# A change to a kernel

A Trainium2 kernel in raw Bass. Each change is traced through the code before it is run; then its result is given, and at the end why.

## The inputs

From the reference program:

~~~python
D_MODEL = 1024
BATCH = 1
SEQ = 256
DEPTH = 2
DEC_BATCH = 8
DEC_SEQ = 4
PAST_LEN = 1024
PAGE_SIZE = 128
N_EVEN = (DEPTH + 1) // 2
N_ODD = DEPTH // 2
H_A = 8
D_A = 64
Q_BLOCK = 128
MIX_A = H_A * D_A
H_B = 4
DK_B = 128
DV_B = 128
CONV_W = 4
DELTA_CHUNK = 64
CONV_DIM = H_B * (2 * DK_B + DV_B)
MIX_B = H_B * DV_B
MIX_EVEN = MIX_A + MIX_B
EVEN_WIDTHS = (MIX_A, MIX_A, MIX_A, H_A, CONV_DIM, H_B, H_B, MIX_B)
EVEN_PROJ = MIX_A * 3 + H_A + CONV_DIM + 2 * H_B + MIX_B
D_C = 2 * D_MODEL
H_C = 8
GD_C = D_C // H_C
CHUNK_C = 128
N_GROUPS = 4
EXPERTS_PER_GROUP = 8
N_EXPERTS = N_GROUPS * EXPERTS_PER_GROUP
TOP_K_INNER = 2
D_EXPERT = 256
EPS = 1e-6
kernel_name = 'fox_deltanet_gmlp_hmoe_step'
~~~

The reference program's inputs, by name, type and shape:

~~~text
x_prompt: float32 [1, 256, 1024]
x_sample: float32 [8, 4, 1024]
cache_k: float32 [1, 80, 128, 8, 64]
cache_v: float32 [1, 80, 128, 8, 64]
cache_logf: float32 [1, 80, 128, 8]
state_delta: float32 [1, 8, 4, 128, 128]
state_conv: float32 [1, 8, 3, 1536]
page_table: int32 [8, 8]
norm_mix: float32 [2, 1024]
norm_ffn: float32 [2, 1024]
norm_final: float32 [1024]
w_in_even: float32 [1, 1024, 3600]
w_out_even: float32 [1, 1024, 1024]
fox_forget_bias: float32 [1, 8]
dn_conv_w: float32 [1, 4, 1536]
dn_a_log: float32 [1, 4]
dn_dt_bias: float32 [1, 4]
dn_norm_w: float32 [1, 128]
w_in_odd: float32 [1, 1024, 4096]
gm_ln_w: float32 [1, 2048]
gm_ln_b: float32 [1, 2048]
gm_spatial_w: float32 [1, 8, 128, 128]
gm_spatial_b: float32 [1, 8, 128]
w_out_odd: float32 [1, 2048, 1024]
moe_router_group: float32 [2, 1024, 4]
moe_router_expert: float32 [2, 1024, 32]
moe_w_gate: float32 [2, 32, 1024, 256]
moe_w_up: float32 [2, 32, 1024, 256]
moe_w_down: float32 [2, 32, 256, 1024]
~~~

## The kernel

This version passes the check below. Parts that the changes do not touch are left out, as marked.

~~~python
from contextlib import ExitStack
import concourse.bass as bass
from concourse import mybir
F32 = mybir.dt.float32
I32 = mybir.dt.int32
ALU = mybir.AluOpType
ACT = mybir.ActivationFunctionType
AX = mybir.AxisListType
P = 128
D = 1024
KD = D // P
TP, NB, QS = 256, 8, 4
# ... lines 13 to 18 left out
NPAGE, PG = 8, 128
# ... lines 20 to 25 left out
NG, EG = 4, 8
NE = NG * EG
DE = 256
FT = DE // P
EC = 32
CS = 2 * EC
QE = P // EC
# ... lines 33 to 36 left out
NQ = NE // QE
# ... lines 38 to 40 left out
MSLOTS, RSLOTS = 3 * QE, 18
UNIT = 2048
EVEN_UNITS, ODD_UNITS, MOE_UNITS = 18, 24, MSLOTS * NQ
X_TURN = 2
X_EXPERT = QE * X_TURN + QE - 1
SWAPPABLE = QE * X_TURN
# ... lines 47 to 58 stand in the diff
  x_new ws_loaded ws_ps ws_done   gm_v_ps gm_v gm_u_ps gm_u gm_sum gm_sq
 gm_m_ps gm_m gm_t_ps gm_t gm_o_ps rl_ps rl_sb rt_e4x rt_exp2 rt_oh rank_ps flag_ready meta_rdy
 p_rdy p_chain pw_rdy spb_ps spb_act spb_dve g_ps xgd xga gu_ps silu act t_ps at_ev dn_ps y_ev o_ps xadd
 hot_ps hot_act hot_dve wd_half dn_half_ps
 rr_done  out_misc dve_chain act_chain pool_chain """.split()
class Named(dict):
    __getattr__ = dict.__getitem__
def build(nc, t):
    ctx = ExitStack()
    with ctx:
        def sb(name, shape, dt=F32):
            return ctx.enter_context(nc.sbuf_tensor(name, shape, dt))
        s = Named({n: ctx.enter_context(nc.semaphore(n)) for n in SEMS})
        s_w = [ctx.enter_context(nc.semaphore(f"w_slot{i}")) for i in range(RSLOTS)]
# ... lines 73 to 79 left out
        ring = arena[:, 0:RSLOTS * UNIT].rearrange("p (s n) -> p s n", s=RSLOTS)
        work = arena[:, SLOTS * UNIT:]
        vquad = ring[:, 0:SLOTS, :].rearrange("p (q b) (j c) -> p q b j c", b=4, j=4)
# ... lines 83 to 92 left out
        esr = sb("esr", [P, NE])
        osel = sb("osel", [P, EC + 1])
        fold = sb("fold", [P, 16])
        rev = sb("rev", [P, NE])
# ... lines 97 to 99 left out
        wr = sb("wr", [P, 2, KD, NG + NE])
        ptab = sb("ptab", [1, NB * NPAGE], I32)
        flag = sb("flag", [1, 2], I32)
        perm = sb("perm", [1, NE], I32)
# ... lines 104 to 211 left out
        av = wk(M + 3072, 2, DE)
# ... lines 213 to 220 left out
        nfw = ring[:, 12, 0:D]
# ... lines 222 to 227 left out
        hot_y, hot_sg = cst[:, 0:QC], cst[:, QC:QC + DE // QE]
# ... lines 229 to 244 left out
        oh12, moved = (rt[:, :, o:o + 2 * NE].rearrange("p t (a e) -> p t a e", a=2) for o in (148, 84))
# ... lines 246 to 253 left out
        WG, WU, WD = t["moe_w_gate"], t["moe_w_up"], t["moe_w_down"]
# ... lines 255 to 258 left out
        def kview(u):
            return ring[:, u % SLOTS, :].rearrange("p (k c) -> p k c", k=KD)
        def cview(u):
            return ring[:, u % SLOTS, :].rearrange("p (c d) -> p c d", c=2)
        def oslot(j):
            return j % SLOTS
        def oview(j):
            return ring[:, oslot(j), :].rearrange("p (c d) -> p c d", c=2)
        RL = MOE_UNITS // MSLOTS
        SEQ = [("unit", u) for u in range(MOE_UNITS)]
        in_slot = [[w for p, w in enumerate(SEQ) if p % RSLOTS == sl] for sl in range(RSLOTS)]
        def place(what):
            sl = SEQ.index(what) % RSLOTS
            return sl, in_slot[sl].index(what)
        def moe_slot(r, u):
            return place(("unit", u))[0] if isinstance(r, int) else u % MSLOTS
        def slot_loads(sl, layer):
            own = len(in_slot[sl]) + ((ROUNDS - 1) * RL if sl < MSLOTS else 0)
            if sl >= SLOTS:
                return layer * own
            return len(range(sl, EVEN_UNITS, SLOTS)) + layer * (own + ODD_UNITS // SLOTS)
        def wait_even(eng, u):
            eng.wait_ge(s_w[u % SLOTS], 16 * (u // SLOTS + 1))
        def wait_odd(eng, j):
            eng.wait_ge(s_w[oslot(j)], 16 * (slot_loads(oslot(j), 1) - ODD_UNITS // SLOTS + j // SLOTS + 1))
        def wait_first(eng, layer, what):
            sl, i = place(what)
            eng.wait_ge(s_w[sl], 16 * (slot_loads(sl, layer) + i + 1))
        def wait_moe(eng, layer, r, u):
            if isinstance(r, int):
                wait_first(eng, layer, ("unit", u))
            else:
                sl = u % MSLOTS
                eng.wait_ge(s_w[sl], 16 * (slot_loads(sl, layer) + len(in_slot[sl]) - RL + u // MSLOTS + 1) + r * (16 * RL))
        def more(eng, layer):
            eng.wait_ge(s.flag_ready, layer + 1)
            return eng.value_load(flag[0:1, layer:layer + 1], min_val=0, max_val=1)
# ... lines 296 to 347 left out
        def out_bank(q, j, first):
            return (5, 6, 7, 0, 1)[j] if first and q == NQ - 2 else row_bank(j)
        block = ctx.enter_context(nc.Block())
        @block.sync
        def _(sp):
            for i, (r0, n) in enumerate(TOK):
                src = t["x_prompt"][0, r0:r0 + n, :] if i < 2 else t["x_sample"].rearrange("b q d -> (b q) d")
                sp.dma_start(x[0:n, i, :], src).then_inc(s.x_loaded, 16)
# ... lines 356 to 364 left out
            for dst, src in small:
                sp.dma_start(dst, src).then_inc(s.small_loaded, 16)
            def load(sl, src):
                sp.dma_start(ring[:, sl, :].rearrange("p (a b) -> p a b", a=src.shape[1]) if len(src.shape) == 3
                             else ring[:, sl, :], src).then_inc(s_w[sl], 16)
            def even_used(u):
                if u < 14:
                    sp.wait_ge(s.proj_ps, 2 * (u + 1))
                elif u < 17:
# ... lines 374 to 376 left out
            def odd_used(j):
                if j < 8:
                    sp.wait_ge(s.gm_v_ps, v_no("s0" if j < 4 else "s1"))
                elif j < 16:
                    sp.wait_ge(s.gm_u_ps, u_no("s0" if j < 12 else "s1" if j < 14 else (3, 1)))
                elif j < 23:
# ... lines 383 to 385 left out
            def place_of(u):
                q, j = u // MSLOTS, u % MSLOTS
                return QE * q + (j // 2 if j < 2 * QE else j - 2 * QE)
            def moe_load(layer, r, u, which=None):
                j = u % MSLOTS
                e = place_of(u)
                m = (WG, WU, WD)[j % 2 if j < 2 * QE else 2]
                w = m[layer, e:e + 1] if which is None else m[layer, bass.ds(which, 1)]
                load(moe_slot(r, u), w.rearrange("e (p k) f -> p (e k f)", p=P))
            def down_half(layer, u, which, hf):
                sl, cs = moe_slot(0, u), slice(512 * hf, 512 * (hf + 1))
# ... lines 397 to 402 stand in the diff
                if j < 2 * QE:
                    sp.wait_ge(s.gu_ps, past(layer, 0, NQ, q + 1))
                else:
                    sp.wait_ge(s.dn_ps, past(layer, 0, NQ, q + 1))
                if place_of(old) == X_EXPERT:
                    sp.wait_ge(s.hot_ps, 4 * layer + (2 if j < 2 * QE else 3))
            def round_free(layer, r, u):
                q, j = u // MSLOTS, u % MSLOTS
# ... lines 411 to 414 left out
            def first_loads(layer):
                for u in range(RSLOTS, MOE_UNITS):
                    if u == MSLOTS * X_TURN:
                        sp.wait_ge(s.flag_ready, layer + 1)
                    which = None
# ... lines 420 to 428 stand in the diff
            def odd_load(j):
                load(oslot(j), odd_src[j])
            def odd_first(r):
                sp.wait_ge(s.gu_ps, past(0, r, NQ, NQ))
                for j in (0, 1, 6, 7):
# ... lines 434 to 446 left out
            for l in range(2):
                rest.append((wr[:, l, :, 0:NG], t["moe_router_group"][l].rearrange("(p k) g -> p k g", k=KD)))
                rest.append((wr[:, l, :, NG:NG + NE], t["moe_router_expert"][l].rearrange("(p k) g -> p k g", k=KD)))
            assert len(rest) == REST
            for dst, src in rest:
                sp.dma_start(dst, src).then_inc(s.rest_loaded, 16)
# ... lines 453 to 459 stand in the diff
                n = (4 * (t // NPAGE) + bl) * NPAGE + t % NPAGE
                return sp.value_load(ptab[0:1, n:n + 1], min_val=0, max_val=ck.shape[0] - 1)
            def k_batch(t):
                if t == 2:
                    sp.wait_ge(s.conv_raw, NCT)
                    sp.wait_ge(s.cs27, 2)
                elif t == 3:
                    sp.wait_ge(s.dl_ss_ps, 1)
                elif t > 3:
                    sp.wait_ge(s.kt_ps, 4 * (t - 4) + 4)
                for bl in range(4):
                    page = pages[t, bl] if (t, bl) in pages else page_no(t, bl)
                    sp.dma_start(kbuf[t % 4][bl:P:4].rearrange("p j c -> p (j c)"), ck[bass.ds(page, 1)]
# ... lines 473 to 479 left out
            sp.wait_ge(s.vpage_free, 64)
            for u in range(14, EVEN_UNITS):
                load(u % SLOTS, even_src[u])
            sp.wait_ge(s.sa_o, 6)
            sp.wait_ge(s.pa_o, HA)
            sp.dma_start(S0[:, :, :], t["state_delta"][0].rearrange("b h k v -> k (b h) v")).then_inc(s.s0_loaded, 16)
            for layer in range(2):
# ... lines 487 to 499 left out
                with sp.If(more(sp, layer) > 0):
                    with sp.Fori(1, ROUNDS) as r:
                        for u in range(MOE_UNITS):
# ... lines 503 to 508 left out
                with sp.Else():
                    for sl in range(MSLOTS):
                        wait_first(sp, layer, in_slot[sl][-1])
                        sp.sem_inc(s_w[sl], 16 * (ROUNDS - 1) * RL)
# ... lines 513 to 521 left out
            for j, i in enumerate(ROWS_FIRST):
                r0, m = TOK[i]
                sp.wait_ge(s.h_ready, rows_no(4) + j + 1)
# ... lines 525 to 529 left out
        def _(pool):
            nonlocal consts_made, ident_made
            n = [0]
            def ch(ins):
                n[0] += 1
                ins.then_inc(s.pool_chain, 1)
                pool.wait_ge(s.pool_chain, n[0])
# ... lines 537 to 543 stand in the diff
            ch(nc.gpsimd.memset(cum[:, :], 1.0))
            sel(ut, [[1, P]], 0, -1)
            ch(nc.gpsimd.memset(osel[:, :], 0.0))
            ch(nc.gpsimd.memset(osel[:, 1:2], 1.0))
            ch(nc.gpsimd.memset(negS[:, :], 0.0))
# ... lines 549 to 576 left out
            ch(nc.gpsimd.iota(turn_of[:, :], pattern=[[-QE * ECODE, NQ]], base=0, channel_multiplier=0,
                              allow_small_or_imprecise_dtypes=True))
            ch(nc.gpsimd.iota(esr[:, :], pattern=[[ECODE, NE]], base=-1, channel_multiplier=0,
                              allow_small_or_imprecise_dtypes=True))
            nc.gpsimd.iota(rev[:, :], pattern=[[-1, NE]], base=NE, channel_multiplier=0,
# ... lines 582 to 588 stand in the diff
                    for pg in range(NPAGE):
# ... lines 590 to 596 stand in the diff
                                        bc(nw[:, 2 * l + 1, :].rearrange("p (k o) -> p k o", o=1), [P, KD, NG + NE]),
                                        ALU.mult).then_inc(s.pool_chain, 1)
            cvp = t["cache_v"][0]
            pool.wait_ge(s.proj_ps, 28)
            pages = {}
            def page_no(grp, qd, bl, gi):
                n = (4 * grp + bl) * NPAGE + 4 * qd + gi
                return pool.value_load(ptab[0:1, n:n + 1], min_val=0, max_val=cvp.shape[0] - 1)
            def v_load(grp, qd):
                for bl in range(4):
                    for gi in range(4):
                        page = pages[qd, bl, gi] if grp else page_no(grp, qd, bl, gi)
                        pool.dma_start(vquad[gi:P:4, qd, bl].rearrange("p j c -> p (j c)"),
                                       cvp[bass.ds(page, 1)].rearrange("a (p j) h d -> (a p) (j h d)", j=4))\
# ... lines 611 to 617 left out
            pool.wait_ge(s.vpage_free, 16)
            v_load(1, 0)
            pool.wait_ge(s.vpage_free, 32)
# ... lines 621 to 625 left out
        def _(pe):
            mm = nc.tensor.matmul
            tr = nc.tensor.transpose
            def hT_copied(n, k):
                pe.wait_ge((s.hT_dve, s.hT_act)[k % 2], 4 * n + k // 2 + 1)
            def transpose_k(n, k, tiles=ROWS_FIRST):
# ... lines 632 to 635 left out
                if 1 in tiles:
                    last.then_inc(s.hT_ps, 1)
            def transpose_tile(src, j, late=()):
                for k in range(KD):
# ... lines 640 to 644 left out
                    if j == 2:
                        last.then_inc(s.hT_ps, 1)
# ... lines 647 to 679 left out
            for j in range(3):
                pe.wait_ge(s.h_ready, j + 1)
                transpose_tile(htok, j)
            def small():
                pe.wait_ge(s.pool_chain, consts_made)
                pe.wait_ge(s.small_loaded, 16 * SMALL)
# ... lines 686 to 754 left out
            def past_sums(grp):
                if grp == 0:
                    pe.wait_ge(s.ks_done, 1)
                for half in range(2):
                    for before in range(2):
                        for g in range(4):
# ... lines 761 to 765 left out
                            elif pg:
# ... lines 767 to 815 left out
            def k_transpose(n):
# ... lines 817 to 819 left out
                if kt_before(n) >= 0:
                    pe.wait_ge((s.kt_act, s.kt_dve)[kt_before(n) % 2], kt_before(n) // 2 + 1)
                for c in range(NPAIR):
                    last = tr(ps[:, kt_bank(n), P * c:P * (c + 1)], kbuf[t % 4][:, n % 4, P * c:P * (c + 1)], ident[:, :])
                last.then_inc(s.kt_ps, 1)
            def page_cols(pg):
                return ps[:, pg // 4, :].rearrange("p (j g a) -> p g j a", g=4, j=4)[:, pg % 4]
            def k_scores(t):
                grp, pg = t // NPAGE, t % NPAGE
                pe.wait_ge(s.kt_act, 2 * t + 2)
                pe.wait_ge(s.kt_dve, 2 * t + 2)
# ... lines 831 to 835 left out
                last.then_inc(s.kpage_free, 1)
            def past_bias(grp):
                pe.wait_ge(s.ks_done, grp + 2)
                if grp:
                    pe.wait_ge(s.sa_exp, 3)
# ... lines 841 to 848 left out
            def delta_rows(j):
# ... lines 850 to 852 left out
                elif j >= 2:
# ... lines 854 to 879 left out
            def k_scores_own(grp):
# ... lines 881 to 884 left out
                last.then_inc(s.sa_s_ps, 1)
            def weights_turned(grp, js):
                for j in js:
                    if j % 4 == 0:
                        pe.wait_ge(s.sa_exp, 3 * grp + j // 4 + 1)
# ... lines 890 to 893 left out
                if 8 in js:
                    last.then_inc(s.sa_pt_ps, 1)
            def values(grp):
                for qd in range(2):
                    pe.wait_ge(s_v[qd], 256 * (grp + 1))
                    for j in range(4):
                        for bl in range(4):
                            mm(ps[32 * bl:32 * bl + 32, 7, :], sPT[:, 4 * qd + j, 32 * bl:32 * bl + 32],
                               vquad[:, qd, bl, j], start=qd == 0 and j == 0, stop=False, skip_group_check=True)\
                                .then_inc(s.vpage_free, 1)
# ... lines 904 to 906 left out
                last.then_inc(s.sa_o_ps, 1)
            def outputs_turned(grp):
                pe.wait_ge(s.sa_o, 3 * grp + 1)
                for c in range(NPAIR):
                    last = tr(ps[:, 5, P * c:P * (c + 1)], sO[:, P * c:P * (c + 1)], ident[:, :])
                last.then_inc(s.sa_o_ps, 1)
            pe.wait_ge(s.dl_qk, 8)
            for grp in range(2):
                for n in range(36 * grp, 32 * grp + 32):
                    if n == 4:
                        past_bias(0)
                    if n == 38:
                        pe.wait_ge(s.sa_o, 3)
# ... lines 920 to 924 left out
                if grp == 0:
                    k_transpose(32)
                    k_transpose(33)
                    pe.wait_ge(s.kt_act, 16)
                    pe.wait_ge(s.kt_dve, 16)
# ... lines 930 to 932 left out
                    pe.wait_ge(s.sa_pt, 1)
# ... lines 934 to 936 left out
                else:
                    delta_rows(0)
                    delta_rows(1)
                    pe.wait_ge(s.kt_act, 32)
                    pe.wait_ge(s.kt_dve, 32)
# ... lines 942 to 944 left out
                    pe.wait_ge(s.sa_pt, 2)
# ... lines 946 to 955 left out
            pe.wait_ge(s.sa_o, 6)
# ... lines 957 to 1017 left out
            def o_sample(h):
                o, hs = ps[:, 6 + h % 2, TP:T], slice(TS * h, TS * (h + 1))
# ... lines 1020 to 1032 left out
            def state_change(j):
# ... lines 1034 to 1036 left out
                hs = slice(TS * h, TS * (h + 1))
# ... lines 1038 to 1063 left out
            def moe(layer, n):
# ... lines 1065 to 1080 left out
                rk = ps[:, 4, 0:3 * NE].rearrange("p (t e) -> p t e", t=3)
                mm(rk, one[0:1, :], bc(esr[0:1, :].rearrange("p (o e) -> p o e", o=1), [1, 3, NE]), start=True, stop=False,
# ... lines 1083 to 1087 left out
                mm(rk[:, 1:3, :], one, bc(ohs[:, 0:1, :], [P, 2, NE]), start=False, stop=False, skip_group_check=True)
                mm(rk[:, 2, :], one, ohs[:, 1, :], start=False, stop=True, skip_group_check=True).then_inc(s.rank_ps, 1)
                for j in range(3):
                    n_ = TOK[j][1]
                    last = mm(ps[:, 1, 0:NE], one[0:n_, :], ohs[0:n_, j, :], start=j == 0, stop=j == 2)
                last.then_inc(s.rank_ps, 1)
                spin(0, 4)
                def round_(r, part, ask=None):
                    def W(sm_, per, n):
                        pe.wait_ge(sm_, past(layer, r, per, n))
                    first = isinstance(r, int)
                    def gather(q, ks):
                        for k in ks:
                            if k == 0:
# ... lines 1102 to 1104 left out
                                if first and q == 0:
                                    pe.wait_ge(s.h_ready, rows_no(n) + 3)
                            if k >= 3:
                                W((s.xgd, s.xga)[(k - 3) % 2], 4 * NQ, 4 * q + (k - 3) // 2 + 1)
                            w = P + EC if first and q == X_TURN else P
                            for i in range(3):
                                last = mm(ps[:, row_bank(k), 0:w], htok[:, i, P * k:P * (k + 1)], pl[:, i, 0:w],
# ... lines 1112 to 1124 stand in the diff
                                          ring[:, sl:sl + 2, DE * k:DE * (k + 1)],
                                          start=k == 0, stop=k == KD - 1)
                        if KD - 1 in ks:
                            last.then_inc(s.gu_ps, 1)
                    def spread():
# ... lines 1130 to 1142 left out
                    def down(q):
                        for j in range(QE):
                            wait_moe(pe, layer, r, MSLOTS * q + 2 * QE + j)
# ... lines 1146 to 1148 left out
                        for f in range(FT):
                            for hf in range(2):
                                for j in range(QE):
                                    w = ring[:, moe_slot(r, MSLOTS * q + 2 * QE + j), :].rearrange("p (c d) -> p c d", c=2)
                                    last = mm(ps[EC * j:EC * (j + 1), 3 + hf, :], avT[:, q % 2, f, EC * j:EC * (j + 1)],
                                              w[:, f, 512 * hf:512 * (hf + 1)], start=f == 0, stop=f == FT - 1)
                        last.then_inc(s.dn_ps, 1)
                    def down_half(hf):
                        q = NQ - 1
                        if hf:
                            pe.wait_ge(s.wd_half, 16 * QE * (layer + 1))
                        else:
                            for j in range(QE):
                                wait_moe(pe, layer, r, MSLOTS * q + 2 * QE + j)
                            W(s.at_ev, NQ, q + 1)
                            W(s.y_ev, 2 * NQ, 2 * q)
                        for f in range(FT):
                            for j in range(QE):
                                w = ring[:, moe_slot(r, MSLOTS * q + 2 * QE + j), :].rearrange("p (c d) -> p c d", c=2)
# ... lines 1168 to 1188 left out
                    def out_rows(q, js=range(5)):
# ... lines 1190 to 1198 left out
                        for j in js:
# ... lines 1200 to 1202 left out
                            if j >= 3 and out_bank(q, j, first) == row_bank(j):
                                W(s.xadd, 5 * NQ, 5 * q + j - 2)
                            mm(ps[:, out_bank(q, j, first), :], pwT[:, q % 2, P * i:P * (i + 1)], ysb[:, 512 * hf:512 * (hf + 1)],
# ... lines 1206 to 1215 left out
                    def hot_gate_up():
                        sl, n_ = place(("unit", MSLOTS * X_TURN + 2 * (X_EXPERT % QE)))[0], DE // QE
                        for k in range(KD):
                            for j in range(QE):
                                c = DE * k + n_ * j
                                last = mm(ps[EC * j:EC * (j + 1), (X_TURN + 1) % 2, 0:2 * n_], xgT[0][:, k, P:P + EC],
                                          ring[:, sl:sl + 2, c:c + n_], start=k == 0, stop=k == KD - 1)
                        last.then_inc(s.hot_ps, 1)
                    def hot_down():
                        pe.wait_ge(s.hot_dve, 3 * layer + 2)
                        rows_taken(X_TURN + 1)
                        w = ring[:, place(("unit", MSLOTS * X_TURN + 2 * QE + X_EXPERT % QE))[0], :].rearrange("p (c d) -> p c d", c=2)
# ... lines 1228 to 1232 left out
                    def hot_out():
# ... lines 1234 to 1236 left out
                        for i in range(2):
                            for j in range(QE):
                                js = slice(EC * j, EC * (j + 1))
                                mm(ps[:, HOT_BANK[j], QC * i:QC * (i + 1)], hot_pT[js, P * i:P * (i + 1)], hot_y[js, :],
                                   start=True, stop=True)
                        for j in range(QE):
                            js = slice(EC * j, EC * (j + 1))
                            last = mm(ps[js, 3, 0:QC], hot_pT[js, TP:T], hot_y[js, :], start=True, stop=True)
                        last.then_inc(s.hot_ps, 1)
                    def turn(q):
                        if q:
                            if q == NQ - 1 and not first:
                                out_rows(q - 1)
                            gate_up(q, range(KD))
                            if first and q == X_TURN:
                                hot_gate_up()
                                pe.wait_ge(s.hot_act, 3 * layer + 1)
                            if first and q == X_TURN + 1:
                                pe.wait_ge(s.hot_act, 3 * layer + 3)
                            if first and q == X_TURN + 3:
# ... lines 1257 to 1259 left out
                            elif first:
                                out_rows(q - 1, (0, 1))
                            act_turn(q)
                            if first and q == NQ - 1:
# ... lines 1264 to 1270 left out
                        if first and q == NQ - 1:
# ... lines 1272 to 1277 left out
                        if first and q == 0:
                            spread()
                        if first and q == X_TURN - 1:
                            hot_in()
                        if first and q == X_TURN:
                            hot_down()
                        if first and q == X_TURN + 2:
                            hot_out()
                    if part == "turns":
# ... lines 1287 to 1295 left out
                    else:
                        for q in range(SPLIT, NQ):
                            turn(q)
                        if not first:
# ... lines 1300 to 1319 left out
            def project(base, ev, bank):
                if ev in ("s0", "s1"):
# ... lines 1322 to 1325 left out
                    for k in range(KD):
                        for qr in range(4):
                            last = mm(ps[TS * qr:TS * (qr + 1), 4, 0:QC], hT[:, k, TP:T],
                                      ring[:, oslot(a + qr), QC * k:QC * (k + 1)], start=k == 0, stop=k == KD - 1)
                else:
                    n, i = ev
                    for k in range(KD):
                        if base == 0 and ev == V_ORDER[0]:
                            hT_copied(2, k)
                        last = mm(ps[:, bank, :], hT[:, k, P * i:P * (i + 1)],
                                  ring[:, oslot(2 * n):oslot(2 * n) + 2, QC * k:QC * (k + 1)], start=k == 0, stop=k == KD - 1)
                return last
            for ev in V_ORDER:
# ... lines 1339 to 1341 left out
                elif ev != "s0":
# ... lines 1343 to 1375 left out
            for ev in U_ORDER:
# ... lines 1377 to 1379 left out
                elif ev == "s1":
# ... lines 1381 to 1435 left out
        def _(act):
# ... lines 1437 to 1442 left out
            act.dma_start(nw[:, 0, :], t["norm_mix"][0].rearrange("(p k) -> p k", k=KD)).then_inc(s.x_loaded, 16)
            act.dma_start(wsm[:, :, 0:8], w_in[:, :, 1536:1544]).then_inc(s.small_loaded, 16)
            act.dma_start(wsm[:, :, 8:16], w_in[:, :, 3080:3088]).then_inc(s.small_loaded, 16)
            def hT_odd(n_, k):
                act.wait_ge(s.hT_ps, KD * n_ + k + 1)
                if n_ % 2:
                    A_(hT[:, k, :], ps[:, x_bank(k), 0:T], ACT.Copy).then_inc(s.hT_act, 1)
                else:
                    A_(hT[:, k, :], ps[:, k, 0:T], ACT.Copy, scale=nw[:, n_, k:k + 1]).then_inc(s.hT_act, 1)
            def scale_rows(n_, i):
                m = TOK[i][1]
                act.wait_ge(s.rr_done, rms_no(n_) + 1)
                A_(htok[0:m, i, :].rearrange("t (k p) -> t p k", k=KD), x[0:m, i, :].rearrange("t (p k) -> t p k", k=KD),
                   ACT.Copy, scale=rr[0:m, 3 * n_ + i:3 * n_ + i + 1]).then_inc(s.h_ready, 1)
            def square(n_, i):
                m = TOK[i][1]
                A_(htok[0:m, i, :], x[0:m, i, :], ACT.Square,
                   accum_out=ss[0:m, 3 * n_ + i:3 * n_ + i + 1]).then_inc(s.ss_done, 1)
            def root(n_, j, i0, i1):
                act.wait_ge(s.ss_done, 3 * n_ + j)
                A_(rms[:, 3 * n_ + i0:3 * n_ + i1], ss[:, 3 * n_ + i0:3 * n_ + i1], ACT.Sqrt, scale=1.0 / D,
                   bias=epsb).then_inc(s.rms_done, 1)
# ... lines 1465 to 1476 left out
            act.wait_ge(s.x_loaded, 64)
# ... lines 1478 to 1539 left out
            for h in range(HA):
# ... lines 1541 to 1553 left out
                if h in (5, 6):
# ... lines 1555 to 1560 left out
                    last.then_inc(s.ks_done, 1)
# ... lines 1562 to 1564 left out
            def k_tile(m):
                act.wait_ge(s.kt_ps, m + 1)
                if m == 4:
                    act.wait_ge(s.out_misc, 16 * 11)
                if m >= 8 and m % 4 == 0:
                    act.wait_ge(s.kpage_free, m // 4 - 1)
                A_(kpT[m // 4 % 2][:, m % 4].rearrange("p c (b a) -> p c a b", b=4),
                   ps[:, kt_bank(m), :].rearrange("p (c a b) -> p c a b", c=NPAIR, b=4), ACT.Copy).then_inc(s.kt_act, 1)
            for grp in range(2):
                for m in range(36 * grp, 32 * grp + 32, 2):
                    k_tile(m)
                act.wait_ge(s.sa_max, grp + 1)
                for q in range(2):
                    A_(sS[:, 512 * q:512 * (q + 1)].rearrange("p (j a g) -> p j g a", j=4, g=4),
                       ps[:, q, :].rearrange("p (j g a) -> p j g a", j=4, g=4), ACT.Exp, bias=pmax[:, 16 + grp:17 + grp],
                       accum_out=psx[:, 3 * grp + q:3 * grp + q + 1]).then_inc(s.sa_exp, 1)
                A_(sS[:, 1024:1056], ps[:, 2, 0:TS], ACT.Exp, bias=pmax[:, 16 + grp:17 + grp],
                   accum_out=psx[:, 3 * grp + 2:3 * grp + 3]).then_inc(s.sa_exp, 1)
                if grp == 0:
                    k_tile(32)
                act.wait_ge(s.sa_pt_ps, grp + 1)
                ch(A_(sPT[:, 0:8, :], ps[:, 5:7, :].rearrange("p a (b c) -> p (a b) c", c=P), ACT.Copy))
                A_(sPT[0:TS, 8, :], ps[0:TS, 7, 0:P], ACT.Copy).then_inc(s.sa_pt, 1)
# ... lines 1588 to 1635 left out
            def moe(layer, n_):
# ... lines 1637 to 1646 left out
                def round_(r, part, ask=None):
                    first = isinstance(r, int)
                    def W(sm_, per, n):
                        act.wait_ge(sm_, past(layer, r, per, n))
                    def rows_in(q):
                        for k in range(1, KD, 2):
                            W(s.g_ps, KD * NQ, KD * q + k + 1)
                            w = P + EC if first and q == X_TURN else P
                            A_(xgT[q % 2][:, k, 0:w], ps[:, row_bank(k), 0:w], ACT.Copy, scale=nw[:, n_, k:k + 1])\
                                .then_inc(s.xga, 1)
                    def turn(q):
# ... lines 1658 to 1660 left out
                        A_(sg[:, q % 2], ps[:, q % 2, 0:DE], ACT.Silu).then_inc(s.silu, 1)
                        if first and q == X_TURN:
                            act.wait_ge(s.hot_ps, 4 * layer + 2)
                            A_(hot_sg, ps[:, (X_TURN + 1) % 2, 0:DE // QE], ACT.Silu).then_inc(s.hot_act, 1)
# ... lines 1665 to 1669 left out
                        if first and q == NQ - 1:
# ... lines 1671 to 1674 left out
                        if first and q == NQ - 1:
                            W(s.dn_ps, NQ, q + 1)
                            A_(ysb[:, 512:1024], ps[:, 4, :], ACT.Copy).then_inc(s.y_ev, 1)
                        if first and q == 0:
# ... lines 1679 to 1681 left out
                        if first and q == X_TURN - 1:
                            act.wait_ge(s.hot_ps, 4 * layer + 1)
                            A_(hot_pT, ps[:, 7, 0:T], ACT.Copy).then_inc(s.hot_act, 1)
                        if first and q == X_TURN:
                            act.wait_ge(s.hot_ps, 4 * layer + 3)
                            A_(hot_y, ps[:, 7, 0:QC], ACT.Copy).then_inc(s.hot_act, 1)
                    if part == "turns":
# ... lines 1689 to 1763 left out
        def _(dve):
# ... lines 1765 to 1770 left out
            def inverse(n_, j, i0, i1):
                dve.wait_ge(s.rms_done, rms_no(n_) + j)
                V.reciprocal(rr[:, 3 * n_ + i0:3 * n_ + i1], rms[:, 3 * n_ + i0:3 * n_ + i1]).then_inc(s.rr_done, 1)
            def hT_even(n_):
                for k in range(0, KD, 2):
                    dve.wait_ge(s.hT_ps, KD * n_ + k + 1)
                    if n_ % 2:
                        V.tensor_copy(hT[:, k, :], ps[:, x_bank(k), 0:T]).then_inc(s.hT_dve, 1)
                    else:
                        V.tensor_scalar(hT[:, k, :], ps[:, k, 0:T], nw[:, n_, k:k + 1], None,
                                        ALU.mult).then_inc(s.hT_dve, 1)
# ... lines 1782 to 1793 left out
            for j, i in enumerate(ROWS_FIRST):
# ... lines 1795 to 1797 left out
                V.tensor_scalar(htok[0:m, i, :], x[0:m, i, :], rr[0:m, i:i + 1], None, ALU.mult).then_inc(s.h_ready, 1)
# ... lines 1799 to 1839 left out
            for c in range(NCT):
# ... lines 1841 to 1843 left out
                for w in range(CW):
# ... lines 1845 to 1848 left out
                    elif w < CW - 1:
# ... lines 1850 to 1861 left out
            ch(last)
            for h in range(HA):
                for i in range(2):
                    last = V.tensor_scalar(maskA[:, h, P * i:P * (i + 1)], negS, nlf[:, i, h:h + 1], None, ALU.add)
            last.then_inc(s.cw_done, 1)
# ... lines 1867 to 1873 stand in the diff
                if pg == 0:
                    last = V.tensor_copy(dst, src)
                else:
                    last = V.tensor_tensor(dst, src, acc[:, :, 32 * pg - 32:32 * pg], ALU.add)
                ch(last)
            V.tensor_copy(rep_q[0:TS, :].rearrange("p (b q) -> p b q", q=QS),
                          bc(ident[0:TS, 0:TS].rearrange("p (b q) -> p b q", q=1), [TS, TS, QS])).then_inc(s.ks_done, 1)
# ... lines 1881 to 1918 left out
            def k_tile(m):
                dve.wait_ge(s.kt_ps, m + 1)
                if m == 5:
                    dve.wait_ge(s.out_misc, 16 * 11)
                if m >= 8 and m % 4 == 1:
                    dve.wait_ge(s.kpage_free, m // 4 - 1)
                V.tensor_copy(kpT[m // 4 % 2][:, m % 4].rearrange("p c (b a) -> p c a b", b=4),
                              ps[:, kt_bank(m), :].rearrange("p (c a b) -> p c a b", c=NPAIR, b=4)).then_inc(s.kt_dve, 1)
# ... lines 1927 to 1956 left out
            for grp in range(2):
                for m in range(36 * grp + 1, 32 * grp + 32, 2):
                    k_tile(m)
                dve.wait_ge(s.sa_s_ps, grp + 1)
                V.tensor_reduce(pmax[:, 16 + grp:17 + grp], ps[:, 0:3, :].rearrange("p a b -> p (a b)")[:, 0:1056],
                                AX.X, ALU.max, negate=True).then_inc(s.sa_max, 1)
# ... lines 1963 to 1967 left out
                dve.wait_ge(s.sa_exp, 3 * grp + 3)
# ... lines 1969 to 1975 left out
                dve.wait_ge(s.sa_o_ps, 2 * grp + 1)
                V.tensor_scalar(sO, ps[:, 7, :], pinv[:, 16 + grp:17 + grp], None, ALU.mult).then_inc(s.sa_o, 1)
# ... lines 1978 to 1980 left out
                dve.wait_ge(s.sa_o_ps, 2 * grp + 2)
                for e in range(2):
# ... lines 1983 to 1987 left out
                    last.then_inc(s.sa_o, 1)
# ... lines 1989 to 2085 left out
            def first_of(dst, eq, width, base):
                rv = bc(rev[:, NE - width:NE].rearrange("p (o c) -> p o c", o=1), [P, 3, width])
# ... lines 2088 to 2090 left out
            def moe(layer, n_):
# ... lines 2092 to 2105 left out
                rv = bc(rev[:, NE - NG:NE].rearrange("p (o c) -> p o c", o=1), [P, 3, NG])
# ... lines 2107 to 2115 left out
                ch(V.tensor_tensor(eqa, lem, bc(v1, [P, 3, NE]), ALU.is_equal))
                first_of(oh1, eqa, NE, 0)
                ch(V.scalar_tensor_tensor(lem, oh1, -2.0 * BIG, lem, ALU.mult, ALU.add))
                ch(V.tensor_reduce(v2, lem, AX.X, ALU.max))
                ch(V.tensor_tensor(eqa, lem, bc(v2, [P, 3, NE]), ALU.is_equal))
                first_of(oh2, eqa, NE, 0)
# ... lines 2122 to 2126 left out
                rank = ps[:, 4, 0:3 * NE].rearrange("p (t e) -> p t e", t=3)
# ... lines 2128 to 2137 left out
                def counts():
                    dve.wait_ge(s.rank_ps, 2 * layer + 2)
                    V.tensor_scalar(over, ps[:, 1, 0:NE], float(EC), None, ALU.is_gt)
                    ch(V.tensor_reduce(fmx, ps[:, 1, 0:NE], AX.X, ALU.max))
                def swap():
# ... lines 2143 to 2147 left out
                    V.tensor_scalar(hx, hrev, -float(ECODE), float(ECODE * (NE - X_EXPERT)), ALU.mult, ALU.add)
# ... lines 2149 to 2161 left out
                    V.tensor_copy(perm[:, :], swap_x[0:1, :]).then_inc(s.flag_ready, 1)
# ... lines 2163 to 2171 left out
                def round_(r, part, ask=None):
# ... lines 2173 to 2201 left out
                    def rows_out(q):
# ... lines 2203 to 2207 left out
                        for j in range(1, 5):
# ... lines 2209 to 2211 left out
                            V.tensor_tensor(xs, xs, ps[:, out_bank(q, j, first), :], ALU.add).then_inc(s.xadd, 1)
# ... lines 2213 to 2252 left out
                    first = isinstance(r, int)
# ... lines 2254 to 2315 left out
                def opening():
# ... lines 2317 to 2319 left out
                    else:
                        dve.wait_ge(s.ws_loaded, 80)
                        for j, i in enumerate(ROWS_FIRST):
# ... lines 2323 to 2325 left out
                            V.scalar_tensor_tensor(htok[0:m, i, :], x[0:m, i, :], rr[0:m, 12 + i:13 + i], nfw[0:m, :],
                                                   ALU.mult, ALU.mult).then_inc(s.h_ready, 1)
# ... lines 2328 to 2342 left out
            dve.wait_ge(s.rest_loaded, 16 * REST)
# ... lines 2344 to 2411 left out
~~~

## The check

Each version is built for the chip and then run in the instruction-level simulator with its race detector on. The run must end, and the outputs must be finite and agree with the reference within bounds. A version can fail by a data race, a semaphore race, a deadlock, NaN or inf, wrong values, a read of memory that it has not written, or a refusal by the build. The simulator fills memory that was never written with NaN and refuses most reads of bytes that still belong to an earlier tile. The race detector takes semaphore waits and drains, with what follows from them, as order. Queue order serves between TensorE's matmuls and transposes, except in the row-tile case below; on another engine it does not order a compute instruction's write after an earlier compute instruction's read, whatever the distance. It also counts as data races, when nothing orders them, two engines on one PSUM bank and 32-partition quadrant, reads included; two matmuls from different row tiles of one tiling mode into one bank and quadrant; and two Pool instructions in which different Q7 cores both read or both write the same 16 partitions, the cores being counted from each operand's start partition. A wait on an engine's compute instruction covers its earlier compute instructions. Most reads of SBUF or PSUM bytes last written under another tensor's name are refused, padding included.

## Change 1, to the kernel above

~~~diff
--- before.py
+++ after.py
@@ -47,12 +47,12 @@
 DC = 2048
 NU = DC // P
 HC = 8
-SEMS = """x_loaded small_loaded rest_loaded pagetab_loaded ss_done rms_done h_ready hT_ps hT_dve hT_act
+SEMS = """x_loaded small_loaded rest_loaded wgu_part ss_done rms_done h_ready hT_ps hT_dve hT_act
  first_ps fz_copied   fz_ln
  proj_ps proj_done w_used kv_ps kv_copied    cs27 cst_done cw_done
   conv_raw conv_done
  pa_s_ps pa_max pa_exp pa_p pa_pt_ps pa_pt pa_o_ps pa_o
- kpage_free vpage_free kt_ps kt_act kt_dve ks_done bias_pages sa_s_ps sa_max sa_exp sa_pt_ps sa_pt sa_o_ps sa_o
+ kpage_free vpage_free kt_ps kt_act kt_dve ks_done pages_in sa_s_ps sa_max sa_exp sa_pt_ps sa_pt sa_o_ps sa_o
  s0_loaded dl_sq dl_ss_ps dl_rms dl_qk dl_tok_ps dl_tok dl_R_ps dl_eR dl_cols_ps dl_cols dl_dt dl_dtx dl_kk_ps dl_kk
  dl_mt dl_u_ps dl_u dl_t_ps dl_t dl_scaled dl_w_ps dl_w dl_qdec   dl_s_ps dl_s
  dl_o_ps dl_o dl_osq dl_oss_ps dl_orms dl_mixed dl_vexp dl_su_ps dl_su dl_st_out
@@ -397,6 +397,12 @@
                 sp.dma_start(ring[:, sl, :].rearrange("p (c d) -> p c d", c=FT)[:, :, cs],
                              WD[layer, bass.ds(which, 1)].rearrange("e (p c) d -> p (e c) d", p=P)[:, :, cs])\
                     .then_inc(s.wd_half if hf else s_w[sl], 16)
+            def rows_part(layer, u, which, part):
+                j, sl = u % MSLOTS, moe_slot(0, u)
+                m = (WG, WU)[j % 2]
+                ks = slice(KD // 2 * DE * part, KD // 2 * DE * (part + 1))
+                sp.dma_start(ring[:, sl, ks], m[layer, bass.ds(which, 1)].rearrange("e (p k) f -> p (e k f)", p=P)[:, ks])\
+                    .then_inc(s_w[sl] if part else s.wgu_part, 16)
             def first_free(layer, u):
                 old = u - RSLOTS
                 q, j = old // MSLOTS, old % MSLOTS
@@ -420,9 +426,16 @@
                     if u >= MSLOTS * X_TURN:
                         which = sp.value_load(perm[0:1, place_of(u):place_of(u) + 1], min_val=0, max_val=NE - 1)
                     first_free(layer, u)
-                    if u < MOE_UNITS - QE:
+                    if u < MOE_UNITS - MSLOTS:
                         moe_load(layer, 0, u, which)
+                    elif u < MOE_UNITS - QE:
+                        rows_part(layer, u, which, 0)
                     else:
+                        if u == MOE_UNITS - QE:
+                            for v in range(MOE_UNITS - MSLOTS, MOE_UNITS - QE):
+                                rows_part(layer, v, sp.value_load(perm[0:1, place_of(v):place_of(v) + 1], min_val=0,
+                                                                  max_val=NE - 1), 1)
+                            which = sp.value_load(perm[0:1, place_of(u):place_of(u) + 1], min_val=0, max_val=NE - 1)
                         down_half(layer, u, which, 0)
                 for u in range(MOE_UNITS - QE, MOE_UNITS):
                     down_half(layer, u, sp.value_load(perm[0:1, place_of(u):place_of(u) + 1], min_val=0, max_val=NE - 1), 1)
@@ -453,7 +466,7 @@
             for u in range(SLOTS, 14):
                 even_used(u - SLOTS)
                 load(u % SLOTS, even_src[u])
-            sp.wait_ge(s.pagetab_loaded, 16)
+            sp.wait_ge(s.pages_in, 16)
             ck = t["cache_k"][0]
             pages = {}
             def page_no(t, bl):
@@ -537,7 +550,7 @@
             def sel(ap, pattern, base, cm, fill=0.0, op=ALU.is_ge):
                 ch(nc.gpsimd.affine_select(out=ap, in_=ap, compare_op=op, fill=fill, base=base,
                                            pattern=pattern, channel_multiplier=cm))
-            pool.dma_start(ptab[:, :], t["page_table"].rearrange("(o b) n -> o (b n)", o=1)).then_inc(s.pagetab_loaded, 16)
+            pool.dma_start(ptab[:, :], t["page_table"].rearrange("(o b) n -> o (b n)", o=1)).then_inc(s.pages_in, 16)
             ch(nc.gpsimd.memset(ident[:, :], 0.0))
             sel(ident[:, :], [[-1, P]], 0, 1, 1.0, ALU.not_equal)
             ident_made = n[0]
@@ -582,7 +595,7 @@
                            allow_small_or_imprecise_dtypes=True).then_inc(s.pool_chain, 1)
             n[0] += 1
             consts_made = n[0]
-            pool.wait_ge(s.pagetab_loaded, 16)
+            pool.wait_ge(s.pages_in, 16)
             cl = t["cache_logf"][0]
             for grp in range(2):
                 with pool.Fori(0, 4) as bl:
@@ -590,7 +603,7 @@
                         page = pool.value_load(ptab[0:1, bass.ds(bl * NPAGE + (grp * 32 + pg), 1)], min_val=0,
                                                max_val=cl.shape[0] - 1)
                         pool.dma_start(lfp[:, grp, pg, bass.ds(bl * 8, 8)],
-                                       cl[bass.ds(page, 1)].rearrange("a r h -> r (a h)")).then_inc(s.bias_pages, 16)
+                                       cl[bass.ds(page, 1)].rearrange("a r h -> r (a h)")).then_inc(s.pages_in, 16)
             pool.wait_ge(s.rest_loaded, 16 * REST)
             for l in range(2):
                 nc.gpsimd.tensor_tensor(wr[:, l], wr[:, l],
@@ -1112,13 +1125,18 @@
                                           start=i == 0, stop=i == 2)
                             last.then_inc(s.g_ps, 1)
                     def gate_up(q, ks):
-                        if 0 in ks:
+                        if first and q == NQ - 1 and 0 in ks:
+                            pe.wait_ge(s.wgu_part, 16 * 2 * QE * (layer + 1))
+                        elif 0 in ks:
                             for j in range(2 * QE):
                                 wait_moe(pe, layer, r, MSLOTS * q + j)
                             if q >= 2:
                                 W(s.act, NQ, q - 1)
                         for k in ks:
                             W((s.xgd, s.xga)[k % 2], 4 * NQ, 4 * q + k // 2 + 1)
+                            if first and q == NQ - 1 and k == KD // 2:
+                                for j in range(2 * QE):
+                                    wait_moe(pe, layer, r, MSLOTS * q + j)
                             for j in range(QE):
                                 sl = moe_slot(r, MSLOTS * q + 2 * j)
                                 last = mm(ps[EC * j:EC * (j + 1), q % 2, :], xgT[q % 2][:, k, EC * j:EC * (j + 1)],
@@ -1867,7 +1885,7 @@
             dve.wait_ge(s.dl_rms, 1)
             V.reciprocal(rec[:, :], rec[:, :]).then_inc(s.dl_rms, 1)
             dve.wait_ge(s.cs27, 2)
-            dve.wait_ge(s.bias_pages, 16 * 64)
+            dve.wait_ge(s.pages_in, 16 * 65)
             ch(V.tensor_scalar(lfp[:, :, :, :], lfp[:, :, :, :], -1.0, None, ALU.mult))
             for pg in range(NPAGE):
                 dst, src = acc[:, :, 32 * pg:32 * pg + 32], lfp[:, :, pg, :]
~~~

### Trace

1. The hunks, in order.
 - SEMS: `pagetab_loaded` gives its place to `wgu_part`, and `bias_pages` to `pages_in`. The number of semaphores is unchanged.
 - SP: the new `rows_part` loads half of a gate or up unit: 1024 of 2048 columns of a ring slot. Part 0 increments `wgu_part`, part 1 increments `s_w[sl]`.
 - SP `first_loads`: units 84 to 91 go in halves. Part 1 of all eight is issued at unit 92.
 - SP, Pool and DVE: the page-table and bias waits move to `pages_in`; DVE waits for 16*65.
 - PE `gate_up`: at `first and q == NQ - 1`, a wait on `wgu_part` replaces the eight `wait_moe` waits and the `s.act` wait. The `wait_moe` waits return at `k == KD // 2`.

2. Can the SP wait `pages_in >= 16` be met by bias pages while the table is still in flight? The table DMA adds 16. Pool executes `pool.wait_ge(s.pages_in, 16)` before it issues any bias DMA, so the first 16 can only be the table's. The Trainium skill's DMA page warns that two DMAs in flight on one semaphore can fill each other's counts; here the second kind starts only after the first has landed in full. A value of 16 or more therefore always implies a complete `ptab`.

3. DVE's count: the loop is `grp` 2 × `bl` 4 × `pg` 8 = 64 DMAs, or 1024, plus the table's 16: 1040 = 16*65. That is every increment the printed code makes on the name, so no partial sum can meet it. Too low would be 1024, which could pass with one page missing; the code has 1040.

4. Shapes in `rows_part`. KD // 2 * DE = 4 * 256 = 1024, so part 0 covers columns 0:1024 and part 1 covers 1024:2048. The source is one expert's matrix viewed `"e (p k) f -> p (e k f)"`, giving [128, 2048], the view `moe_load` uses, then sliced by the same columns. In PE, `ring[:, sl:sl + 2, DE * k:DE * (k + 1)]` for k = 0..3 reads columns 0:1024, and for k = 4..7 the rest. The split matches the wait at k = 4.

5. Units and slots. NQ = 8, MSLOTS = 12, MOE_UNITS = 96. Units 84..91 have j = 0..7, so `(WG, WU)[j % 2]` agrees with `moe_load`. Slots u % 18 are 12, 13, 14, 15, 16, 17, 0, 1; PE's pairs begin at 12, 14, 16 and 0, all adjacent pairs. `which` is set, since u >= 24.

6. Semaphore totals. Part 0 gives 8 * 16 = 128 = 16 * 2 * QE per layer, and PE waits for 128 and then 256: full sums. Each unit still adds exactly 16 to its slot's `s_w`, so `place` and `slot_loads` keep their values. SP's Else branch waits for `in_slot[sl][-1]`, units 90 and 91 for slots 0 and 1, which part 1 reaches. Each half is waited for under its own semaphore before its columns are read.

7. Could SP and PE block one another, since part 1 waits behind `first_free(92)`? For u = 84, old is 66 (q = 5, j = 6), needing `gu_ps` for turn 5. For 86..89, old is 68..71 (q = 5, j = 8..11), needing `dn_ps` through turn 5. For 90..92, old is 72..74 (q = 6), needing `gu_ps` through turn 6. None needs turn 7. Gate_up of turn 6 needs units 72..79, already issued whole. Units 93..95 map to 75..77, again `gu_ps` of turn 6. The order of `down(5)` inside a PE turn is left out, but that dependence existed before for the same loads. No cycle appears.

8. Overwriting. Part 0 is issued after `first_free` of its own unit, so the slot's reader has finished. Part 1 comes later on the same queue, after the same waits. The halves are disjoint columns, so part 1 landing while PE reads part 0 touches different bytes. For later writers, `gu_ps` of turn 7 is incremented by the last k, after PE has waited for both halves; `odd_first` waits for `gu_ps` past NQ. The final norm weight in slot 12 is loaded on a left-out line.

9. The dropped wait: `W(s.act, NQ, q - 1)` required six activations, turns 0..5, before turn 7 writes bank 1. Turn 5's gate/up result in bank 1 is read by ACT's Silu and by DVE's product. Is the order lost? In `turn`, PE calls `act_turn(q)` after `gate_up(q)`, so turns 5 and 6 precede `gate_up(7)` on the queue. `act_turn`'s body is left out, but it turns the activation result into `avT` (the names `av`, `t_ps`, `at_ev`, `avT` follow one another). Transposing turn 5's `av` on PE requires the activation to have finished, and therefore the read of bank 1.

10. A second route for that order: `gate_up(7)` at k = 0 waits for `xgd` count 29, a DVE copy of turn 7's gathered rows, and a wait on an engine's compute instruction covers its earlier compute instructions. DVE's loop order is left out, so this is only support. ACT's turn-5 Silu precedes the DVE product through `s.silu`. Bank 1 also serves `hot_sg` in turn 3's time, and `turn` waits `hot_act` there. `out_bank(6, 4, True)` is bank 1 too, but `turn(7)` prints `out_rows(q - 1, (0, 1))` only after `gate_up`, and banks 5 and 6 serve j = 0 and 1. The suspicion closes by data dependence rather than by a printed wait.

11. Expert choice. The part-1 loop reads `perm` for v = 84..91 anew, then `which` is loaded again for u = 92 before `down_half`. Both halves use `place_of(v)`, so they name the same expert. `perm` was written before `flag_ready`, which SP waited for at unit 24. The later `perm` reads for second halves follow these on SP, so the next layer's rewrite meets no newly exposed last reader.

12. Accumulation. The new waits between k = 3 and k = 4 pause PE with four groups open in bank 1, at different 32-partition quadrants. The skill's PSUM page holds different quadrants of one bank independent, and no other matmul enters between.

13. Weighing. The riskiest new access is turn 7's write of bank 1 without the explicit `s.act` wait; it is closed by PE's earlier `act_turn(5)` and `act_turn(6)`, whose wait lines are not printed. The reads of half-loaded slots are closed by `wgu_part` and the k = 4 waits, and the shared `pages_in` by Pool's wait. The forecast is a pass.

Verdict before the run: it passes the check (chance of passing: 84 in 100).

### Result

The version passed the check. It also gave the right result on a Trainium2 chip.

## Why change 1 passed

A near version failed with a semaphore race:

~~~text
SemaphoreRace: SP (I-2284) increments semaphore 225:wd_half from 128 to 144 and is not ordered after PE (I-9984)'s wait for it >= 128, which can be met by SP (I-1966) (incremented it to 16), SP (I-1981) (incremented it to 32), SP (I-1996) (incremented it to 48), SP (I-2011) (incremented it to 64), SP (I-2026) (incremented it to 80), SP (I-2041) (incremented it to 96), SP (I-2056) (incremented it to 112), SP (I-2071) (incremented it to 128) and also by SP (I-1981) (incremented it to 32), SP (I-1996) (incremented it to 48), SP (I-2011) (incremented it to 64), SP (I-2026) (incremented it to 80), SP (I-2041) (incremented it to 96), SP (I-2056) (incremented it to 112), SP (I-2071) (incremented it [cut]
~~~

From that version to this one:

~~~diff
--- before.py
+++ after.py
@@ -48,10 +48,10 @@
 NU = DC // P
 HC = 8
-SEMS = """x_loaded small_loaded rest_loaded pagetab_loaded ss_done rms_done h_ready hT_ps hT_dve hT_act
+SEMS = """x_loaded small_loaded rest_loaded wgu_part ss_done rms_done h_ready hT_ps hT_dve hT_act
  first_ps fz_copied   fz_ln
  proj_ps proj_done w_used kv_ps kv_copied    cs27 cst_done cw_done
   conv_raw conv_done
  pa_s_ps pa_max pa_exp pa_p pa_pt_ps pa_pt pa_o_ps pa_o
- kpage_free vpage_free kt_ps kt_act kt_dve ks_done bias_pages sa_s_ps sa_max sa_exp sa_pt_ps sa_pt sa_o_ps sa_o
+ kpage_free vpage_free kt_ps kt_act kt_dve ks_done pages_in sa_s_ps sa_max sa_exp sa_pt_ps sa_pt sa_o_ps sa_o
  s0_loaded dl_sq dl_ss_ps dl_rms dl_qk dl_tok_ps dl_tok dl_R_ps dl_eR dl_cols_ps dl_cols dl_dt dl_dtx dl_kk_ps dl_kk
  dl_mt dl_u_ps dl_u dl_t_ps dl_t dl_scaled dl_w_ps dl_w dl_qdec   dl_s_ps dl_s
@@ -403,5 +403,5 @@
                 ks = slice(KD // 2 * DE * part, KD // 2 * DE * (part + 1))
                 sp.dma_start(ring[:, sl, ks], m[layer, bass.ds(which, 1)].rearrange("e (p k) f -> p (e k f)", p=P)[:, ks])\
-                    .then_inc(s_w[sl] if part else s.wd_half, 16)
+                    .then_inc(s_w[sl] if part else s.wgu_part, 16)
             def first_free(layer, u):
                 old = u - RSLOTS
@@ -467,5 +467,5 @@
                 even_used(u - SLOTS)
                 load(u % SLOTS, even_src[u])
-            sp.wait_ge(s.pagetab_loaded, 16)
+            sp.wait_ge(s.pages_in, 16)
             ck = t["cache_k"][0]
             pages = {}
@@ -551,5 +551,5 @@
                 ch(nc.gpsimd.affine_select(out=ap, in_=ap, compare_op=op, fill=fill, base=base,
                                            pattern=pattern, channel_multiplier=cm))
-            pool.dma_start(ptab[:, :], t["page_table"].rearrange("(o b) n -> o (b n)", o=1)).then_inc(s.pagetab_loaded, 16)
+            pool.dma_start(ptab[:, :], t["page_table"].rearrange("(o b) n -> o (b n)", o=1)).then_inc(s.pages_in, 16)
             ch(nc.gpsimd.memset(ident[:, :], 0.0))
             sel(ident[:, :], [[-1, P]], 0, 1, 1.0, ALU.not_equal)
@@ -596,5 +596,5 @@
             n[0] += 1
             consts_made = n[0]
-            pool.wait_ge(s.pagetab_loaded, 16)
+            pool.wait_ge(s.pages_in, 16)
             cl = t["cache_logf"][0]
             for grp in range(2):
@@ -604,5 +604,5 @@
                                                max_val=cl.shape[0] - 1)
                         pool.dma_start(lfp[:, grp, pg, bass.ds(bl * 8, 8)],
-                                       cl[bass.ds(page, 1)].rearrange("a r h -> r (a h)")).then_inc(s.bias_pages, 16)
+                                       cl[bass.ds(page, 1)].rearrange("a r h -> r (a h)")).then_inc(s.pages_in, 16)
             pool.wait_ge(s.rest_loaded, 16 * REST)
             for l in range(2):
@@ -1127,5 +1127,5 @@
                     def gate_up(q, ks):
                         if first and q == NQ - 1 and 0 in ks:
-                            pe.wait_ge(s.wd_half, 16 * (3 * QE * layer + 2 * QE))
+                            pe.wait_ge(s.wgu_part, 16 * 2 * QE * (layer + 1))
                         elif 0 in ks:
                             for j in range(2 * QE):
@@ -1175,5 +1175,5 @@
                         q = NQ - 1
                         if hf:
-                            pe.wait_ge(s.wd_half, 16 * 3 * QE * (layer + 1))
+                            pe.wait_ge(s.wd_half, 16 * QE * (layer + 1))
                         else:
                             for j in range(QE):
@@ -1886,5 +1886,5 @@
             V.reciprocal(rec[:, :], rec[:, :]).then_inc(s.dl_rms, 1)
             dve.wait_ge(s.cs27, 2)
-            dve.wait_ge(s.bias_pages, 16 * 64)
+            dve.wait_ge(s.pages_in, 16 * 65)
             ch(V.tensor_scalar(lfp[:, :, :, :], lfp[:, :, :, :], -1.0, None, ALU.mult))
             for pg in range(NPAGE):
~~~

The place most easily broken is the count that releases PE's first half of the last turn. `rows_part` adds 16 for each of eight units, so `pe.wait_ge(s.wgu_part, 16 * 2 * QE * (layer + 1))` asks for 128, then 256: each time everything ever added to that name so far. Layer 1's part 0 loads come behind `first_free` and the layer's `flag_ready` wait, so nothing can lift the count past 128 before PE has waited.

The near version put those increments on `wd_half`, which `down_half` also raises for the second halves. There PE waited for 16 * 2 * QE = 128 of a layer's 192. The message shows eight SP increments bringing it to 128 and a ninth, I-2284, going to 144, not ordered after PE (I-9984)'s wait. With the ninth in flight, the wait can be met while one of the eight halves has not landed. The DMA page says the same of DMAs sharing one semaphore.

The separate name `wgu_part` removes the ninth. The room comes from `pages_in`, where `pool.wait_ge(s.pages_in, 16)` precedes every bias DMA and DVE's 16*65 is the whole total. The rule comes from the message and the DMA page.

The trace in hindsight. Steps 2, 3 and 6 decided it: each wait can be met only once every increment it needs has come. Step 6 tests part 0's total but does not say why layer 1's increments cannot reach the count before layer 0's wait; `flag_ready` and `first_free` order them.

Step 10 is wrong in one side remark: `hot_gate_up` writes bank 1 in turn 2 (`q == X_TURN`), where ACT also reads it, not in turn 3's time, and the `hot_act` wait of turn 3 is printed after `gate_up`. The verdict does not rest on it. Step 9 leans on `act_turn`'s left-out body, step 10 on DVE's left-out order, and step 8 leaves the slot 12 load of `nfw` to a left-out line; the pass settles these for the simulator, and the chip run gave the right result.

To carry over. When a DMA load is split and its first part is waited for early, check that the wait equals everything added to that semaphore so far, with each further DMA increment ordered after the wait or after the increments that the wait counts.
